# A change to a kernel

A Trainium2 kernel in Tile. Each change is traced through the code before it is run; then its result is given, and at the end why.

## The inputs

From the reference program:

~~~python
D_MODEL = 1024
BATCH = 1
SEQ = 1024
DEPTH = 1
CTX_LEN = 256
GRID_W = 64
D_CONV = 1024
CONV_W = 3
N_Q_HEADS = 8
N_KV_HEADS = 2
HEAD_DIM = 128
GROUP = N_Q_HEADS // N_KV_HEADS
ROPE_THETA = 10000.0
D_FF = 2816
Q_BLOCK = 128
EPS = 1e-6
N_MOD = 9
Q_W = N_Q_HEADS * HEAD_DIM
KV_W = N_KV_HEADS * HEAD_DIM
PIECE_WIDTHS = (D_CONV, D_CONV, D_CONV, Q_W, KV_W, KV_W, 2 * D_MODEL)
D_IN = int(sum(PIECE_WIDTHS))
SPLITS = tuple(int(s) for s in np.cumsum(PIECE_WIDTHS)[:-1])
kernel_name = "hybrid_shortconv_gqa_macaron_dit_layer"
_drawn_inputs = setup_inputs
def setup_inputs(seed: int = 0) -> dict:
    key = jax.random.key(seed)
    ks = jax.random.split(key, 24)
    def nrm(k, shape, scale):
        return jax.random.normal(k, shape, jnp.float32) * scale
    def gain(k, shape):
        return 1.0 + 0.1 * jax.random.normal(k, shape, jnp.float32)
    L = DEPTH
    return {
        "x": nrm(ks[0], (BATCH, SEQ, D_MODEL), 1.0),
        "c": nrm(ks[1], (BATCH, D_MODEL), 1.0),
        "ctx": nrm(ks[2], (BATCH, CTX_LEN, D_MODEL), 1.0),
        "c_ctx": nrm(ks[3], (D_MODEL,), 1.0),
        "w_mod": nrm(ks[4], (L, D_MODEL, N_MOD * D_MODEL), 0.5 * D_MODEL ** -0.5),
        "b_mod": nrm(ks[5], (L, N_MOD * D_MODEL), 0.02),
        "norm1_g": gain(ks[6], (L, D_MODEL)),
        "norm2_g": gain(ks[7], (L, D_MODEL)),
        "norm3_g": gain(ks[8], (L, D_MODEL)),
        "ffn1_w_in": nrm(ks[9], (L, D_MODEL, 2 * D_FF), D_MODEL ** -0.5),
        "ffn1_w_out": nrm(ks[10], (L, D_FF, D_MODEL), D_FF ** -0.5),
        "w_in": nrm(ks[11], (L, D_MODEL, D_IN), D_MODEL ** -0.5),
        "conv_w": nrm(ks[12], (L, CONV_W, D_CONV), CONV_W ** -0.5),
        "q_norm_g": gain(ks[13], (L, HEAD_DIM)),
        "k_norm_g": gain(ks[14], (L, HEAD_DIM)),
        "w_branch_conv": nrm(ks[15], (L, D_CONV, D_MODEL), D_CONV ** -0.5),
        "w_branch_attn": nrm(ks[16], (L, Q_W, D_MODEL), Q_W ** -0.5),
        "w_out": nrm(ks[17], (L, D_MODEL, D_MODEL), D_MODEL ** -0.5),
        "ffn2_w_in": nrm(ks[18], (L, D_MODEL, 2 * D_FF), D_MODEL ** -0.5),
        "ffn2_w_out": nrm(ks[19], (L, D_FF, D_MODEL), D_FF ** -0.5),
        "final_g": gain(ks[20], (D_MODEL,)),
    }
def setup_inputs(seed=0):
    import zlib
    import numpy as np
    out = dict(_drawn_inputs(seed))
    spreads = {}
    factors = {'ctx': 8.0,
     'c_ctx': 5.192,
     'b_mod': 2.722,
     'norm1_g': 3.453,
     'norm3_g': 4.015,
     'q_norm_g': 8.0,
     'k_norm_g': 8.0}
    for name, (base, spread) in spreads.items():
        noise = np.random.default_rng([zlib.crc32(name.encode()), seed]).standard_normal(out[name].shape)
        drawn = base * np.exp(spread * noise) if base else spread * noise
        out[name] = __import__('jax').numpy.asarray(drawn.astype(out[name].dtype))
    for name, factor in factors.items():
        out[name] = (out[name] * factor).astype(out[name].dtype)
    return out
~~~

## The kernel

This version passes the check below.

~~~python
import math
from contextlib import ExitStack
import concourse.bass as bass
import concourse.tile as tile
from concourse import mybir
from concourse._compat import with_exitstack
from concourse.masks import make_identity
F32 = mybir.dt.float32
F32R = mybir.dt.float32r
I32 = mybir.dt.int32
AF = mybir.ActivationFunctionType
ALU = mybir.AluOpType
AX = mybir.AxisListType
PSUM = bass.MemoryType.PSUM
DRAM = bass.MemoryType.DRAM
P = 128
D = 1024
KD = D // P
L = 1024
CT = 256
FF = 2816
NH = FF // P
HD = 128
NQ = 8
NKV = 2
EPS = 1e-6
SCALE = HD ** -0.5
D_IN = 6656
O_BG, O_CG, O_VC, O_Q, O_K, O_V, O_GC, O_GA = 0, 1024, 2048, 3072, 4096, 4352, 4608, 5632
C0, C1, CC = ("l", 0, 512), ("l", 512, 512), ("c", 0, CT)
A_BUFS = 38
W_BUFS = 4
AHEAD = 2
SLOT = 1024
@with_exitstack
def tile_dit_layer(
    ctx: ExitStack,
    tc: tile.TileContext,
    x: bass.AP,
    c: bass.AP,
    ctxt: bass.AP,
    c_ctx: bass.AP,
    w_mod: bass.AP,
    b_mod: bass.AP,
    norm1_g: bass.AP,
    norm2_g: bass.AP,
    norm3_g: bass.AP,
    ffn1_w_in: bass.AP,
    ffn1_w_out: bass.AP,
    w_in: bass.AP,
    conv_w: bass.AP,
    q_norm_g: bass.AP,
    k_norm_g: bass.AP,
    w_bc: bass.AP,
    w_ba: bass.AP,
    w_out: bass.AP,
    ffn2_w_in: bass.AP,
    ffn2_w_out: bass.AP,
    final_g: bass.AP,
    rope: bass.AP,
    out: bass.AP,
):
    nc = tc.nc
    act, dve, pool, pe, sp = nc.scalar, nc.vector, nc.gpsimd, nc.tensor, nc.sync
    const = ctx.enter_context(tc.tile_pool(name="const", bufs=1))
    apool = ctx.enter_context(tc.tile_pool(name="apool", bufs=A_BUFS))
    wpool = ctx.enter_context(tc.tile_pool(name="wpool", bufs=5))
    tpool = ctx.enter_context(tc.tile_pool(name="tpool", bufs=9))
    spool = ctx.enter_context(tc.tile_pool(name="spool", bufs=4))
    psum = ctx.enter_context(tc.tile_pool(name="psum", bufs=4, space=PSUM))
    dram = ctx.enter_context(tc.tile_pool(name="dram", bufs=1, space=DRAM))
    n_tiles = [0]
    def uniq(s):
        n_tiles[0] += 1
        return f"{s}_{n_tiles[0]}"
    def atile(name, shape=(P, SLOT), dt=F32):
        return apool.tile(list(shape), dt, tag="A", name=uniq(name))
    def ttile(name, n=512, dt=F32):
        t = tpool.tile([P, 512], dt, tag="t", name=uniq(name))
        return t[:, :n]
    def small(name, n, dt=F32):
        return spool.tile([P, n], dt, tag=f"s{n}_{name}", name=uniq(name))
    def ps_s(n=512):
        return psum.tile([P, 512], F32, tag="s", name=uniq("ps"), bufs=5)[:, :n]
    def ps_t(n=512):
        return psum.tile([P, 512], F32, tag="t", name=uniq("pt"), bufs=2)[:, :n]
    def ps_o(n=512):
        return psum.tile([P, 512], F32, tag="o", name=uniq("po"), bufs=1)[:, :n]
    strict = [False]
    def matmul(out, w, x, start, stop, pinned=False):
        inst = pe.matmul(out, w, x, start=start, stop=stop)
        if pinned or strict[0]:
            tc.keep_in_program_order(inst)
    def transpose(out, in_, pinned=False):
        n = in_.shape[0]
        inst = pe.transpose(out, in_, ident[:n, :n])
        if pinned or strict[0]:
            tc.keep_in_program_order(inst)
    ident = const.tile([P, P], F32, name="ident")
    make_identity(nc, ident[:])
    ones = const.tile([P, 1], F32, name="ones")
    dve.memset(ones[:], 1.0)
    ones_r = const.tile([P, 1], F32R, name="ones_r")
    act.copy(out=ones_r[:], in_=ones[:])
    cols = const.tile([P, P], F32, name="cols")
    bcol = const.tile([P, 72], F32, name="bcol")
    voff, n_vec = {}, [0]
    def load_vectors(group, rows):
        raw = const.tile([P, P], F32, name=f"vraw{group}")
        r0 = 0
        for name, v in rows:
            n = v.shape[0] // P
            sp.dma_start(out=raw[r0 : r0 + n, :], in_=v.rearrange("(a b) -> a b", b=P))
            voff[name] = n_vec[0] + r0
            r0 += n
        pv = ps_t(r0)
        transpose(pv, raw[:r0, :])
        dst = bcol[:] if group == "b" else cols[:, n_vec[0] : n_vec[0] + r0]
        dve.tensor_copy(out=dst, in_=pv)
        n_vec[0] += r0 if group != "b" else 0
    load_vectors(0, [("c", c[0]), ("cc", c_ctx)])
    def col(name, k=0):
        o = voff[name] + k
        return cols[:, o : o + 1]
    silu_c = const.tile([P, 16], F32, name="silu_c")
    act.activation(out=silu_c[:], in_=cols[:, :16], func=AF.Silu)
    modl = const.tile([P, 72], F32, name="modl")
    modc = const.tile([P, 40], F32, name="modc")
    def split(src, hi, lo, lo_eng=None, hi_eng=None):
        if hi_eng is dve:
            dve.tensor_copy(out=hi, in_=src)
        else:
            act.copy(out=hi, in_=src)
        (lo_eng or dve).tensor_sub(out=lo, in0=src, in1=hi.bitcast(F32))
    def load_w(src, shape, lo_eng=None):
        raw = wpool.tile([P, SLOT], F32, tag="raw", name=uniq("raw"), bufs=3)
        hi = wpool.tile([P, SLOT], F32R, tag="wh", name=uniq("wh"), bufs=W_BUFS)
        lo = wpool.tile([P, SLOT], F32R, tag="wl", name=uniq("wl"), bufs=W_BUFS)
        a, b = shape
        sp.dma_start(out=raw[:].rearrange("p (a b) -> p a b", a=a), in_=src)
        split(raw[:], hi[:], lo[:], lo_eng)
        v = lambda t: t[:].rearrange("p (a b) -> p a b", a=a)
        return v(hi), v(lo)
    def load_cols(w, o, lo_eng=None):
        return load_w(w[:, o : o + P].rearrange("(k p) n -> p k n", p=P), (KD, P), lo_eng)
    def load_rows(w, r, lo_eng=None):
        return load_w(w[r : r + P, :].rearrange("p (k n) -> p k n", n=P), (KD, P), lo_eng)
    def mm3(ps, terms, k0=0, k1=None):
        last = len(terms) - 1
        for i, (wh, wl, xh, xl) in list(enumerate(terms))[k0:k1]:
            matmul(ps, wh, xh, start=(i == 0), stop=False)
            matmul(ps, wh, xl, start=False, stop=False)
            matmul(ps, wl, xh, start=False, stop=(i == last))
    def mm3_together(groups, tick):
        half = len(groups[0][1]) // 2
        for k in range(half):
            for ps, terms in groups:
                mm3(ps, terms, k, k + 1)
            tick()
        for ps, terms in groups:
            mm3(ps, terms, half)
            tick()
    def rsqrt_cols(a, n):
        y = small("rs_y", n)
        t = small("rs_t", n)
        dve.tensor_scalar(
            out=y[:].bitcast(I32), in0=a.bitcast(I32), scalar1=-0.5, scalar2=1597463007.0,
            op0=ALU.mult, op1=ALU.add,
        )
        for _ in range(3):
            dve.scalar_tensor_tensor(out=t[:], in0=y[:], scalar=-0.5, in1=y[:], op0=ALU.mult, op1=ALU.mult)
            dve.tensor_mul(out=t[:], in0=t[:], in1=a)
            dve.scalar_tensor_tensor(out=y[:], in0=t[:], scalar=1.5, in1=y[:], op0=ALU.add, op1=ALU.mult)
        return y
    def rstd_cols(acc, n, dim):
        nt = n // P
        pss = ps_t(nt)
        for j in range(nt):
            matmul(pss[:, j : j + 1], acc[:, j * P : (j + 1) * P], ones[:], start=True, stop=True, pinned=True)
        a = small("rs_a", nt)
        dve.tensor_scalar(out=a[:], in0=pss, scalar1=dim * EPS, scalar2=None, op0=ALU.add)
        return rsqrt_cols(a[:], nt)
    def bcast(y, n):
        pr = ps_t(n)
        for j in range(n // P):
            transpose(pr[:, j * P : (j + 1) * P], y[:, j : j + 1].to_broadcast([P, P]), pinned=True)
        return pr
    def later_mod(m, quick=False):
        nv = 2 if m < 5 else 1
        b = bcol[:, m * 8 : (m + 1) * 8]
        for half in range(2):
            accs = [ttile(f"macc{v}") for v in range(nv)]
            o = m * D + half * 512
            for k in range(KD):
                if not quick:
                    raw = ttile("rawm")
                    sp.dma_start(out=raw, in_=w_mod[0, k * P : (k + 1) * P, o : o + 512])
                else:
                    if k % 2 == 0:
                        raw2 = atile("rawm", (P, 2, 512))
                        sp.dma_start(
                            out=raw2[:], in_=w_mod[0, k * P : (k + 2) * P, o : o + 512].rearrange("(a p) n -> p a n", p=P)
                        )
                    raw = raw2[:, k % 2]
                for v in range(nv):
                    s = silu_c[:, v * 8 + k : v * 8 + k + 1]
                    if k == 0:
                        dve.tensor_scalar(out=accs[v], in0=raw, scalar1=s, scalar2=None, op0=ALU.mult)
                    elif m in (0, 2) and v == 1:
                        t = ttile("mprod")
                        act.activation(out=t, in_=raw, func=AF.Copy, scale=s)
                        pool.tensor_add(out=accs[v], in0=accs[v], in1=t)
                    else:
                        dve.scalar_tensor_tensor(
                            out=accs[v], in0=raw, scalar=s, in1=accs[v], op0=ALU.mult, op1=ALU.add
                        )
                yield
            if quick:
                pm = ps_t(8)
                for v, mod in enumerate((modl, modc)):
                    for j in range(4):
                        i = v * 4 + j
                        matmul(pm[:, i : i + 1], accs[v][:, j * P : (j + 1) * P], ones[:], start=True, stop=True)
                    o = m * 8 + half * 4
                    dve.tensor_add(out=mod[:, o : o + 4], in0=pm[:, v * 4 : v * 4 + 4], in1=bcol[:, o : o + 4])
                yield
                continue
            for v, mod in enumerate((modl, modc)[:nv]):
                ah, al = ttile("acch", dt=F32R), ttile("accl", dt=F32R)
                split(accs[v], ah, al)
                pm = ps_t()
                matmul(pm[:1], ones_r[:], ah, start=True, stop=False)
                matmul(pm[:1], ones_r[:], al, start=False, stop=True)
                row = ttile("mrow")
                act.copy(out=row[:1], in_=pm[:1])
                mcol = small("mcol", 4)
                for j in range(4):
                    sp.dma_start(out=mcol[:, j : j + 1], in_=row[:1, j * P : (j + 1) * P])
                h = slice(half * 4, half * 4 + 4)
                dve.tensor_add(out=mod[:, m * 8 + half * 4 : m * 8 + half * 4 + 4], in0=mcol[:], in1=b[:, h])
            yield
    def load_mods_now(m):
        sc = silu_c[:].rearrange("p (v k) -> p k v", k=KD)
        pm = ps_t(16)
        for half in range(2):
            pr = ps_s()
            for kk in range(KD // 2):
                raw = atile("rawm")
                rv = raw[:].rearrange("p (a b) -> p a b", a=2)
                o = m * D + half * 512
                sp.dma_start(
                    out=rv,
                    in_=w_mod[0, kk * 256 : (kk + 1) * 256, o : o + 512].rearrange("(a p) n -> p a n", p=P),
                )
                for a in range(2):
                    k = 2 * kk + a
                    matmul(pr[:2], sc[:, k], rv[:, a, :], start=(k == 0), stop=(k == KD - 1))
            row = ttile("mrow")
            act.copy(out=row[:2], in_=pr[:2])
            for j in range(4):
                i = 2 * (half * 4 + j)
                transpose(pm[:, i : i + 2], row[:2, j * P : (j + 1) * P])
        pv2 = pm.rearrange("p (k v) -> p v k", v=2)
        for v, mod in enumerate((modl, modc)):
            dve.tensor_add(out=mod[:, m * 8 : (m + 1) * 8], in0=pv2[:, v], in1=bcol[:, m * 8 : (m + 1) * 8])
    def norm_gain(name, m, gname):
        g = {}
        for s, mod in (("l", modl), ("c", modc)):
            if s == "c" and m >= 5:
                continue
            t = const.tile([P, 8], F32, name=f"{name}_{s}")
            dve.tensor_scalar(
                out=t[:], in0=mod[:, (m + 1) * 8 : (m + 2) * 8], scalar1=1.0, scalar2=math.sqrt(D),
                op0=ALU.add, op1=ALU.mult,
            )
            o = voff[gname]
            dve.tensor_mul(out=t[:], in0=t[:], in1=cols[:, o : o + 8])
            g[s] = t
        return g
    def half_gate(name, m):
        g = {}
        for s, mod in (("l", modl), ("c", modc)):
            if s == "c" and m >= 5:
                continue
            t = const.tile([P, 8], F32, name=f"{name}_{s}")
            dve.tensor_scalar(out=t[:], in0=mod[:, m * 8 : (m + 1) * 8], scalar1=0.5, scalar2=None, op0=ALU.mult)
            g[s] = t
        return g
    class Stream:
        def __init__(self, name, dt, n_lat=KD, ctx_too=True):
            self.lat = [atile(f"{name}l{k}", dt=dt) for k in range(n_lat)]
            self.ctx = [atile(f"{name}c{k}", dt=dt) for k in range(2)] if ctx_too else None
        def __call__(self, k, ch):
            s, o, n = ch
            if s == "l":
                return self.lat[k][:, o : o + n]
            return self.ctx[k // 4][:, (k % 4) * CT : (k % 4 + 1) * CT]
    def sum_squares(xs, ch):
        n = ch[2]
        acc, acc2 = ttile("sq_acc", n), ttile("sq_acc2", n)
        for k in range(KD):
            sq = (acc, acc2)[k] if k < 2 else ttile("sq", n)
            act.activation(out=sq, in_=xs(k, ch), func=AF.Square)
            if k >= 2:
                a, eng = ((acc, dve), (acc2, pool))[k % 2]
                eng.tensor_add(out=a, in0=a, in1=sq)
        dve.tensor_add(out=acc, in0=acc, in1=acc2)
        return acc
    def modulated_norm(xs, hh, hl, ch, gain, mod, m):
        s, o, n = ch
        y = rstd_cols(sum_squares(xs, ch), n, D)
        yield
        pr = bcast(y, n)
        for k in range(KD):
            if k == KD // 2:
                yield
            t = ttile("nt", n)
            dve.tensor_mul(out=t, in0=xs(k, ch), in1=pr)
            dve.tensor_scalar(
                out=t, in0=t, scalar1=gain[s][:, k : k + 1], scalar2=mod[s][:, m * 8 + k : m * 8 + k + 1],
                op0=ALU.mult, op1=ALU.add,
            )
            split(t, hh(k, ch), hl(k, ch), dve if k % 3 == 0 else pool)
        yield
    mods = {"l": modl, "c": modc}
    def run(steps, n=None):
        if n is None:
            for _ in steps:
                pass
        else:
            for _ in range(n):
                next(steps, None)
    def ffn(xs, hh, hl, w_i, w_o, gate, chunks, tick, last_chunks=None, after=lambda ch, d: None, ws0=None):
        for pr in range(NH // 2):
            js = (2 * pr, 2 * pr + 1)
            hid, ws, slots = {}, {}, {}
            def terms(j, i, ch):
                wh, wl = ws[j][i]
                return [(wh[:, k], wl[:, k], hh(k, ch), hl(k, ch)) for k in range(KD)]
            def hidden(j, ch, pa, pb):
                n = ch[2]
                if n == CT:
                    if "c" not in slots:
                        slots["c"] = atile("hidc", (P, 4, CT), F32R)
                    g = slots["c"][:, 2 * (j % 2) : 2 * (j % 2) + 2]
                else:
                    g = atile("hid", (P, 2, 512), F32R)[:]
                hid[j, ch] = g
                sa = ttile("sa", n)
                act.activation(out=sa, in_=pa, func=AF.Silu)
                dve.tensor_mul(out=sa, in0=sa, in1=pb)
                split(sa, g[:, 0], g[:, 1])
            def products(j, ch):
                pa, pb = ps_s(ch[2]), ps_s(ch[2])
                mm3(pa, terms(j, 0, ch))
                tick(pr)
                mm3(pb, terms(j, 1, ch))
                hidden(j, ch, pa, pb)
                tick(pr)
            def weights(j):
                ws[j] = load_cols(w_i, j * P), load_cols(w_i, FF + j * P)
            if pr == 0:
                ws.update(ws0 or {})
                for j in js:
                    if j not in ws:
                        weights(j)
                for ch in chunks:
                    if ch == C0:
                        pab = [ps_s() for _ in range(4)]
                        mm3_together([(pab[i], terms(js[i // 2], i % 2, ch)) for i in range(4)], lambda: tick(0))
                        for i, j in enumerate(js):
                            hidden(j, ch, pab[2 * i], pab[2 * i + 1])
                    else:
                        for j in js:
                            products(j, ch)
            else:
                for j in js:
                    weights(j)
                    for ch in chunks:
                        products(j, ch)
            wo = [load_rows(w_o, j * P) for j in js]
            for ch in chunks if pr < NH // 2 - 1 or last_chunks is None else last_chunks:
                s, o, n = ch
                full = ch if s == "c" else (C0, C1)[o // 512]
                a = o - full[1]
                for d in range(KD):
                    po = ps_s(n)
                    mm3(po, [
                        (
                            wo[i][0][:, d], wo[i][1][:, d],
                            hid[j, full][:, 0, a : a + n], hid[j, full][:, 1, a : a + n],
                        )
                        for i, j in enumerate(js)
                    ])
                    dve.scalar_tensor_tensor(
                        out=xs(d, ch), in0=po, scalar=gate[s][:, d : d + 1], in1=xs(d, ch),
                        op0=ALU.mult, op1=ALU.add,
                    )
                    if pr == NH // 2 - 1:
                        after(ch, d)
    xs = Stream("x", F32)
    def fetch_tokens(ch):
        s, o, n = ch
        src = x[0] if s == "l" else ctxt[0]
        toks = []
        for j in range(n // P):
            t = atile("xtok")
            sp.dma_start(out=t[:], in_=src[o + j * P : o + (j + 1) * P, :])
            toks.append(t)
        return toks
    def turn_tokens(ch, toks):
        n = ch[2]
        for k in range(KD):
            pt = ps_t(n)
            for j, t in enumerate(toks):
                transpose(pt[:, j * P : (j + 1) * P], t[:, k * P : (k + 1) * P])
            (act.copy if k % 2 else dve.tensor_copy)(out=xs(k, ch), in_=pt)
    strict[0] = True
    load_vectors("b", [("b", b_mod[0])])
    load_mods_now(1)
    t0 = fetch_tokens(C0)
    load_vectors(1, [
        ("g1", norm1_g[0]), ("g2", norm2_g[0]), ("g3", norm3_g[0]), ("gf", final_g), ("qg", q_norm_g[0]),
        ("kg", k_norm_g[0]), ("w0", conv_w[0, 0]), ("w1", conv_w[0, 1]), ("w2", conv_w[0, 2]),
    ])
    gain1 = norm_gain("gain1", 0, "g1")
    w0 = {0: (load_cols(ffn1_w_in[0], 0), load_cols(ffn1_w_in[0], FF))}
    turn_tokens(C0, t0)
    h_hi, h_lo = Stream("h1h", F32R), Stream("h1l", F32R)
    norm0, norm1, normc = (modulated_norm(xs, h_hi, h_lo, ch, gain1, mods, 0) for ch in (C0, C1, CC))
    run(norm0, 1)
    shift1 = later_mod(0, True)
    run(shift1, KD + 1)
    run(norm0, 1)
    t1 = fetch_tokens(C1)
    run(shift1, KD)
    w0[1] = load_cols(ffn1_w_in[0], P), load_cols(ffn1_w_in[0], FF + P)
    tx = fetch_tokens(CC)
    gate1 = {}
    def all_later_mods():
        yield from later_mod(2)
        gate1.update(half_gate("gate1", 2))
        for m in range(3, 9):
            yield from later_mod(m)
    steps, ticks = all_later_mods(), [0]
    def tick1(pr):
        ticks[0] += 1
        t = ticks[0]
        if t == 2:
            turn_tokens(C1, t1)
        elif t == 4:
            run(norm1, 1)
            run(shift1)
            run(norm0)
        elif t == 5:
            run(norm1)
        elif t == 6:
            turn_tokens(CC, tx)
        elif t == 7:
            run(normc, 1)
        elif t == 8:
            run(normc)
        if t >= 5:
            run(steps, 1 if pr else 2)
        if t == 10:
            strict[0] = False
    gain2 = {}
    h2_hi, h2_lo = Stream("h2h", F32R), Stream("h2l", F32R)
    xd = dram.tile([KD, P, L], F32, name="xd")
    zd = dram.tile([KD, P, L], F32, name="zd")
    gd = dram.tile([KD, P, L], F32, name="gd")
    def second_norms():
        for ch in (C0, C1, CC):
            yield from modulated_norm(xs, h2_hi, h2_lo, ch, gain2, mods, 3)
            if ch[0] == "l":
                for k in range(KD):
                    sp.dma_start(out=xd[k, :, ch[1] : ch[1] + 512], in_=xs(k, ch))
    norms2, ticks2 = second_norms(), [0]
    def after1(ch, d):
        if ch == C1 and d == KD - 1:
            run(steps)
            gain2.update(norm_gain("gain2", 3, "g2"))
            run(norms2, 1)
        if ch == CC and d == KD - 1:
            run(norms2, 2)
    ffn(xs, h_hi, h_lo, ffn1_w_in[0], ffn1_w_out[0], gate1, (C0, C1, CC), tick1, after=after1, ws0=w0)
    h_hi, h_lo = h2_hi, h2_lo
    def tick2():
        ticks2[0] += 1
        if ticks2[0] in (3, 9):
            run(norms2, 1)
        if ticks2[0] in (5, 11):
            run(norms2, 3)
    wi = w_in[0]
    def terms(w, ch):
        return [(w[0][:, k], w[1][:, k], h_hi(k, ch), h_lo(k, ch)) for k in range(KD)]
    def proj(ps, w, ch):
        mm3(ps, terms(w, ch))
    y_hi = [None] * KD
    y_lo = [None] * KD
    for i in range(KD):
        wc, wv = (load_cols(wi, o + i * P) for o in (O_CG, O_VC))
        wb = load_cols(wi, O_BG + i * P, pool if i == 0 else dve)
        u = atile("u")
        pbs = []
        for ch in (C0, C1):
            pc, pv_, pb = ps_s(), ps_s(), ps_s()
            if i == 0:
                mm3_together([(pc, terms(wc, ch)), (pv_, terms(wv, ch)), (pb, terms(wb, ch))], tick2)
            else:
                proj(pc, wc, ch)
                proj(pv_, wv, ch)
                proj(pb, wb, ch)
            cg = ttile("cg")
            act.copy(out=cg, in_=pc)
            dve.tensor_mul(out=u[:, ch[1] : ch[1] + 512], in0=cg, in1=pv_)
            pbs.append(pb)
        if i == 0:
            run(norms2)
        y_hi[i], y_lo[i] = atile("yh", dt=F32R), atile("yl", dt=F32R)
        for ch, pb in zip((C0, C1), pbs):
            o = ch[1]
            y = ttile("y")
            dve.tensor_scalar(out=y, in0=u[:, o : o + 512], scalar1=col("w1", i), scalar2=None, op0=ALU.mult)
            for j in (0, 2):
                a, b = max(o, 1 - j), min(o + 512, L + 1 - j)
                ya = y[:, a - o : b - o]
                dve.scalar_tensor_tensor(
                    out=ya, in0=u[:, a + j - 1 : b + j - 1], scalar=col(f"w{j}", i), in1=ya, op0=ALU.mult, op1=ALU.add
                )
            dve.tensor_mul(out=y, in0=y, in1=pb)
            split(y, y_hi[i][:, o : o + 512], y_lo[i][:, o : o + 512])
    for j in range(KD):
        wb, wg = load_cols(w_bc[0], j * P), load_cols(wi, O_GC + j * P)
        for ch in (C0, C1):
            o = ch[1]
            pz, pg = ps_s(), ps_s()
            mm3(pz, [
                (wb[0][:, k], wb[1][:, k], y_hi[k][:, o : o + 512], y_lo[k][:, o : o + 512]) for k in range(KD)
            ])
            proj(pg, wg, ch)
            sg = ttile("sg")
            act.activation(out=sg, in_=pg, func=AF.Sigmoid)
            dve.tensor_mul(out=sg, in0=sg, in1=pz)
            sp.dma_start(out=zd[j, :, o : o + 512], in_=sg)
    def load_256(o):
        return [
            load_w(wi[h * 512 : (h + 1) * 512, o : o + 256].rearrange("(k p) n -> p k n", p=P), (4, 256))
            for h in range(2)
        ]
    def proj_256(ps, w, ch, o):
        mm3(ps, [
            (h_hi(k, ch)[:, o : o + P], h_lo(k, ch)[:, o : o + P], w[k // 4][0][:, k % 4], w[k // 4][1][:, k % 4])
            for k in range(KD)
        ])
    vw = load_256(O_V)
    v_hi = [atile("vh", (P, 4, 256), F32R) for _ in range(2)]
    v_lo = [atile("vl", (P, 4, 256), F32R) for _ in range(2)]
    v_ctx = atile("vc", (P, 4, 256), F32R)
    def v_tile(kt):
        if kt < 2:
            return v_ctx[:, kt], v_ctx[:, 2 + kt]
        return v_hi[(kt - 2) // 4][:, (kt - 2) % 4], v_lo[(kt - 2) // 4][:, (kt - 2) % 4]
    for kt in range(10):
        ch = CC if kt < 2 else C0 if kt < 6 else C1
        o = (kt if kt < 2 else (kt - 2) % 4) * P
        pv_ = ps_s(256)
        proj_256(pv_, vw, ch, o)
        split(pv_, *v_tile(kt))
    rope_t = [atile("rope", (P, KD, HD)) for _ in range(2)]
    for i in range(2):
        sp.dma_start(out=rope_t[i][:], in_=rope[i])
    hg = const.tile([P, 2, HD], F32, name="hg")
    pg = ps_t(2 * P)
    for i, (name, f) in enumerate((("qg", math.sqrt(HD) * SCALE), ("kg", math.sqrt(HD)))):
        transpose(pg[:, i * P : (i + 1) * P], col(name).to_broadcast([P, P]))
        dve.tensor_scalar(out=hg[:, i], in0=pg[:, i * P : (i + 1) * P], scalar1=f, scalar2=None, op0=ALU.mult)
    def heads2(w, ch, g, dst):
        s, o, n = ch
        nt = n // P
        xt, ss = [], small("ss", 2 * nt)
        for b in range(nt // 2):
            ps = ps_s()
            for t in range(2):
                proj_256(ps[:, t * 256 : (t + 1) * 256], w, ch, (2 * b + t) * P)
            xb, sq = ttile("xb"), ttile("hsq")
            act.copy(out=xb, in_=ps)
            for i in range(4):
                act.activation(
                    out=sq[:, i * HD : (i + 1) * HD], in_=xb[:, i * HD : (i + 1) * HD], func=AF.Square,
                    accum_out=ss[:, 4 * b + i : 4 * b + i + 1],
                )
            xt.append(xb)
        yield
        a = small("ssa", 2 * nt)
        dve.tensor_scalar(out=a[:], in0=ss[:], scalar1=HD * EPS, scalar2=None, op0=ALU.add)
        y = rsqrt_cols(a[:], 2 * nt)
        for b, xb in enumerate(xt):
            for i in range(4):
                xi = xb[:, i * HD : (i + 1) * HD]
                dve.scalar_tensor_tensor(
                    out=xi, in0=xi, scalar=y[:, 4 * b + i : 4 * b + i + 1], in1=hg[:, g], op0=ALU.mult, op1=ALU.mult
                )
            if s == "c":
                continue
            sw = ttile("hsw")
            for t in range(2):
                tt = o // P + 2 * b + t
                part = lambda a: a[:, t * 256 : (t + 1) * 256].rearrange("p (h a b f) -> p h a b f", h=2, a=2, b=2)
                for half in range(2):
                    tab = rope_t[1][:, tt].rearrange("p (a b f) -> p a b f", a=2, b=2)[:, None, :, half]
                    pool.tensor_mul(
                        out=part(sw)[:, :, :, half], in0=part(xb)[:, :, :, 1 - half],
                        in1=tab.to_broadcast([P, 2, 2, 32]),
                    )
                xv = xb[:, t * 256 : (t + 1) * 256].rearrange("p (h d) -> p h d", h=2)
                dve.tensor_mul(out=xv, in0=xv, in1=rope_t[0][:, tt][:, None].to_broadcast([P, 2, HD]))
            dve.tensor_add(out=xb, in0=xb, in1=sw)
        yield
        for h in range(2):
            pt = ps_t(n)
            for j in range(nt):
                src = xt[j // 2][:, (j % 2) * 256 + h * HD : (j % 2) * 256 + (h + 1) * HD]
                transpose(pt[:, j * P : (j + 1) * P], src, pinned=True)
            dst(h, pt)
        yield
    k_lat = [[atile("kl", dt=F32R) for _ in range(2)] for _ in range(NKV)]
    k_ctx = atile("kc", (P, 4, CT), F32R)
    q_f = []
    def heads():
        w = load_256(O_K)
        yield heads2(w, CC, 1, lambda h, pt: split(pt, k_ctx[:, 2 * h], k_ctx[:, 2 * h + 1]))
        for ch in (C0, C1):
            yield heads2(w, ch, 1, lambda h, pt, ch=ch: split(
                pt, *(t[:, ch[1] : ch[1] + 512] for t in k_lat[h])
            ))
        for i in range(NQ // 2):
            w = load_256(O_Q + i * 256)
            q2 = [atile("q") for _ in range(2)]
            q_f.extend(q2)
            for ch in (C0, C1):
                yield heads2(w, ch, 0, lambda h, pt, q2=q2, ch=ch: act.copy(
                    out=q2[h][:, ch[1] : ch[1] + 512], in_=pt
                ))
    def attn_gate(j, between=lambda: None):
        wg = load_cols(wi, O_GA + j * P)
        for ch in (C0, C1):
            between()
            o = ch[1]
            pg = ps_s()
            proj(pg, wg, ch)
            sg = ttile("sg")
            act.activation(out=sg, in_=pg, func=AF.Sigmoid)
            sp.dma_start(out=gd[j, :, o : o + 512], in_=sg)
    before = iter(())
    for h in heads():
        run(before, 1)
        run(h, 1)
        run(before)
        before = h
    run(before, 1)
    attn_gate(0)
    run(before)
    for j in range(1, KD - 2):
        attn_gate(j)
    o_hi = [None] * NQ
    o_lo = [None] * NQ
    class Unit:
        def __init__(self, hd, ch):
            self.hd, self.ch, self.g = hd, ch, hd // (NQ // NKV)
        def begin(self):
            o = self.ch[1]
            self.qs = wpool.tile([P, 2, 512], F32R, tag="wl", name=uniq("qs"), bufs=W_BUFS)
            split(q_f[self.hd][:, o : o + 512], self.qs[:, 0], self.qs[:, 1])
            self.pc = atile("pc", (P, 4, CT))
            self.pl = []
            self.rsum = small("rsum", 4)
        def scores(self, qt):
            g = self.g
            qh, ql = (self.qs[:, i, qt * P : (qt + 1) * P] for i in range(2))
            if qt % 2 == 0:
                self.sx = ps_s()
            sx = self.sx[:, (qt % 2) * CT : (qt % 2 + 1) * CT]
            parts = [(self.pc[:, qt], sx)]
            mm3(sx, [(qh, ql, k_ctx[:, 2 * g], k_ctx[:, 2 * g + 1])])
            m3, nm, rs = small("m3", 3), small("nm", 1), small("rs", 3)
            dve.reduce_max(out=m3[:, 0:1], in_=sx, axis=AX.X)
            if self.hd == 0 and self.ch[1] == 0 and qt < 2:
                pl = wpool.tile([P, SLOT], F32, tag="raw", name=uniq("pl"), bufs=3)
            else:
                pl = atile("pl")
            self.pl.append(pl)
            for j in range(2):
                ps = ps_s()
                kh, kl = (t[:, j * 512 : (j + 1) * 512] for t in k_lat[g])
                mm3(ps, [(qh, ql, kh, kl)])
                dve.reduce_max(out=m3[:, j + 1 : j + 2], in_=ps, axis=AX.X)
                parts.append((pl[:, j * 512 : (j + 1) * 512], ps))
            dve.tensor_reduce(out=nm[:], in_=m3[:], axis=AX.X, op=ALU.max, negate=True)
            for j, (dst, ps) in enumerate(parts):
                act.activation(out=dst, in_=ps, func=AF.Exp, bias=nm[:], accum_out=rs[:, j : j + 1])
            dve.reduce_sum(out=self.rsum[:, qt : qt + 1], in_=rs[:], axis=AX.X)
        def turn(self, kt):
            pt = ps_t()
            for qt in range(4):
                src = self.pc[:, qt, kt * P : (kt + 1) * P] if kt < 2 else self.pl[qt][:, (kt - 2) * P : (kt - 1) * P]
                transpose(pt[:, qt * P : (qt + 1) * P], src)
            pts = wpool.tile([P, 2, 512], F32R, tag="wh", name=uniq("pts"), bufs=W_BUFS)
            split(pt, pts[:, 0], pts[:, 1])
            return pts
        def values(self, kt, pts):
            if kt == 0:
                self.po = ps_o()
            po = self.po
            vh, vl = (v[:, self.g * HD : (self.g + 1) * HD] for v in v_tile(kt))
            matmul(po, vh, pts[:, 0], start=(kt == 0), stop=False)
            matmul(po, vh, pts[:, 1], start=False, stop=False)
            matmul(po, vl, pts[:, 0], start=False, stop=(kt == 9))
        def output(self):
            rinv, of = small("rinv", 4), ttile("of")
            if self.ch[1] == 0:
                o_hi[self.hd], o_lo[self.hd] = atile("oh", dt=F32R), atile("ol", dt=F32R)
            dve.reciprocal(out=rinv[:], in_=self.rsum[:])
            pr = ps_t()
            for qt in range(4):
                transpose(pr[:, qt * P : (qt + 1) * P], rinv[:, qt : qt + 1].to_broadcast([P, P]))
            act.copy(out=of, in_=self.po)
            dve.tensor_mul(out=of, in0=of, in1=pr)
            o = self.ch[1]
            split(of, o_hi[self.hd][:, o : o + 512], o_lo[self.hd][:, o : o + 512])
        def second(self):
            turned = {}
            for kt in range(10 + AHEAD):
                if kt < 10:
                    turned[kt] = self.turn(kt)
                if kt >= AHEAD:
                    self.values(kt - AHEAD, turned.pop(kt - AHEAD))
                yield
            self.output()
    m_hi = [atile("mh", dt=F32R) for _ in range(KD)]
    m_lo = [atile("ml", dt=F32R) for _ in range(KD)]
    wa = {}
    def merge(j, ch):
        if j not in wa:
            wa[j] = load_cols(w_ba[0], j * P)
        w, o = wa[j], ch[1]
        ga, z = ttile("ga"), ttile("z")
        sp.dma_start(out=ga, in_=gd[j, :, o : o + 512])
        sp.dma_start(out=z, in_=zd[j, :, o : o + 512])
        ps = ps_s()
        mm3(ps, [
            (w[0][:, k], w[1][:, k], o_hi[k][:, o : o + 512], o_lo[k][:, o : o + 512]) for k in range(KD)
        ])
        dve.tensor_mul(out=ga, in0=ga, in1=ps)
        dve.tensor_add(out=ga, in0=ga, in1=z)
        split(ga, m_hi[j][:, o : o + 512], m_lo[j][:, o : o + 512])
    units = [Unit(hd, ch) for hd in range(NQ) for ch in (C0, C1)]
    u = units[0]
    u.begin()
    first_scores = iter(range(4))
    for j in (KD - 2, KD - 1):
        attn_gate(j, lambda: u.scores(next(first_scores)))
    for u in units[1:]:
        before = units[units.index(u) - 1].second()
        u.begin()
        for qt in range(4):
            u.scores(qt)
            run(before, 3)
        run(before)
    before = units[-1].second()
    run(before, 4)
    merge(0, C0)
    run(before, 4)
    merge(1, C0)
    run(before)
    for j in range(KD):
        for ch in (C0, C1):
            if (j, ch) not in ((0, C0), (1, C0)):
                merge(j, ch)
    xs = Stream("x2", F32, ctx_too=False)
    gain3 = norm_gain("gain3", 6, "g3")
    gate3 = half_gate("gate3", 8)
    h_hi, h_lo = Stream("h3h", F32R, ctx_too=False), Stream("h3l", F32R, ctx_too=False)
    first = modulated_norm(xs, h_hi, h_lo, C0, gain3, mods, 6)
    for d0 in range(0, KD, 4):
        ws = [load_cols(w_out[0], d * P) for d in range(d0, d0 + 4)]
        for d in range(d0, d0 + 4):
            sp.dma_start(out=xs.lat[d][:], in_=xd[d])
        for ch in (C0, C1):
            o = ch[1]
            for d in range(d0, d0 + 4):
                w = ws[d - d0]
                ps = ps_s()
                mm3(ps, [
                    (w[0][:, k], w[1][:, k], m_hi[k][:, o : o + 512], m_lo[k][:, o : o + 512]) for k in range(KD)
                ])
                dve.scalar_tensor_tensor(
                    out=xs(d, ch), in0=ps, scalar=modl[:, 40 + d : 41 + d], in1=xs(d, ch), op0=ALU.mult, op1=ALU.add
                )
                if ch == C1 and d == 5:
                    run(first, 1)
                if ch == C1 and d == 6:
                    run(first)
    rest, ticks = modulated_norm(xs, h_hi, h_lo, C1, gain3, mods, 6), [0]
    def tick3(pr):
        ticks[0] += 1
        if ticks[0] == 3:
            run(rest, 1)
        if ticks[0] == 5:
            run(rest)
    gf = const.tile([P, 8], F32, name="gfin")
    dve.tensor_scalar(
        out=gf[:], in0=cols[:, voff["gf"] : voff["gf"] + 8], scalar1=math.sqrt(D), scalar2=None, op0=ALU.mult
    )
    def final(ch):
        s, o, n = ch
        acc = sum_squares(xs, ch)
        yk = []
        for k in range(KD):
            y = atile("yf")
            act.activation(out=y[:, :n], in_=xs(k, ch), func=AF.Copy, scale=gf[:, k : k + 1])
            yk.append(y)
        rstd = rstd_cols(acc, n, D)
        yield
        for j in range(n // P):
            ot = atile("ot")
            for half in range(2):
                pt = ps_s()
                for i in range(4):
                    transpose(pt[:, i * P : (i + 1) * P], yk[half * 4 + i][:, j * P : (j + 1) * P])
                oh = ot[:, half * 512 : (half + 1) * 512]
                if half:
                    act.activation(out=oh, in_=pt, func=AF.Copy, scale=rstd[:, j : j + 1])
                else:
                    dve.tensor_scalar(out=oh, in0=pt, scalar1=rstd[:, j : j + 1], scalar2=None, op0=ALU.mult)
            sp.dma_start(out=out[0, o + j * P : o + (j + 1) * P, :], in_=ot[:])
    last_chunks = (C0, ("l", 512, 256), ("l", 768, 256))
    finals = [final(ch) for ch in last_chunks]
    def after2(ch, d):
        if ch == last_chunks[1] and d == KD - 1:
            run(finals[0], 1)
        if ch == last_chunks[2] and d == KD // 2:
            run(finals[0])
            run(finals[1], 1)
    ffn(xs, h_hi, h_lo, ffn2_w_in[0], ffn2_w_out[0], gate3, (C0, C1), tick3, last_chunks, after2)
    run(finals[1])
    run(finals[2])
_INS = [
    "x", "c", "ctx", "c_ctx", "w_mod", "b_mod", "norm1_g", "norm2_g", "norm3_g", "ffn1_w_in", "ffn1_w_out",
    "w_in", "conv_w", "q_norm_g", "k_norm_g", "w_branch_conv", "w_branch_attn", "w_out", "ffn2_w_in",
    "ffn2_w_out", "final_g",
]
_OUTS = [((1, 1024, 1024), "float32")]
def _rope_tables():
    import numpy as np
    n_freq = HD // 4
    inv = (np.float32(10000.0) ** (-np.arange(n_freq, dtype=np.float32) / np.float32(n_freq))).astype(np.float32)
    pos = np.stack([np.arange(L) // 64, np.arange(L) % 64]).astype(np.float32)
    ang = (pos[:, None, :] * inv[None, :, None]).astype(np.float32)
    cos, sin = np.cos(ang), np.sin(ang)
    cs = np.stack([cos, cos], axis=1).reshape(HD, L)
    sn = np.stack([-sin, sin], axis=1).reshape(HD, L)
    t = np.stack([cs, sn]).astype(np.float32).reshape(2, HD, KD, P)
    return np.ascontiguousarray(t.transpose(0, 3, 2, 1))
def kernel(**inputs):
    import numpy as _np
    import concourse.bacc as _bacc
    import concourse.tile as _tile
    from concourse import mybir as _mybir
    from concourse.bass_utils import run_bass_kernel_spmd as _run
    nc = _bacc.Bacc("TRN2", target_bir_lowering=False, num_devices=1, dynamic_dma_scratch_size=1024)
    arrays, args = {}, []
    for name in _INS:
        a = _np.ascontiguousarray(inputs[name])
        arrays[f"in_{name}_dram"] = a
        args.append(nc.dram_tensor(f"in_{name}_dram", a.shape, _mybir.dt.from_np(a.dtype), kind="ExternalInput").ap())
    a = _rope_tables()
    arrays["in_rope_dram"] = a
    args.append(nc.dram_tensor("in_rope_dram", a.shape, _mybir.dt.from_np(a.dtype), kind="ExternalInput").ap())
    for i, (shape, dtype) in enumerate(_OUTS):
        dt = _mybir.dt.from_np(_np.dtype(dtype))
        args.append(nc.dram_tensor(f"out_{i}_dram", shape, dt, kind="ExternalOutput").ap())
    with _tile.TileContext(nc) as tc:
        tile_dit_layer(tc, *args)
    r = _run(nc, [arrays], core_ids=[0])
    got = tuple(r.results[0][f"out_{i}_dram"] for i in range(len(_OUTS)))
    return got[0]
~~~

## The check

Each version is built for the chip and then run in the instruction-level simulator with its race detector on. The run must end, and the outputs must be finite and agree with the reference within bounds. A version can fail by a data race, a semaphore race, a deadlock, NaN or inf, wrong values, a read of memory that it has not written, or a refusal by the build. The simulator fills memory that was never written with NaN and refuses most reads of bytes that still belong to an earlier tile. Tile gives a tile its slot at its first write; tiles of one tag take their slots in the order in which the code first writes them, while other ready work may be reordered; a deadlock over slots is found when the kernel is built.

## Change 1, to the kernel above

~~~diff
--- before.py
+++ after.py
@@ -185,10 +185,10 @@
         for j in range(n // P):
             transpose(pr[:, j * P : (j + 1) * P], y[:, j : j + 1].to_broadcast([P, P]), pinned=True)
         return pr
-    def later_mod(m, quick=False):
+    def later_mod(m, quick=False, halves=(0, 1)):
         nv = 2 if m < 5 else 1
         b = bcol[:, m * 8 : (m + 1) * 8]
-        for half in range(2):
+        for half in halves:
             accs = [ttile(f"macc{v}") for v in range(nv)]
             o = m * D + half * 512
             for k in range(KD):
@@ -198,7 +198,7 @@
                 else:
                     if k % 2 == 0:
                         raw2 = atile("rawm", (P, 2, 512))
-                        sp.dma_start(
+                        act.dma_start(
                             out=raw2[:], in_=w_mod[0, k * P : (k + 2) * P, o : o + 512].rearrange("(a p) n -> p a n", p=P)
                         )
                     raw = raw2[:, k % 2]
@@ -223,7 +223,7 @@
                         matmul(pm[:, i : i + 1], accs[v][:, j * P : (j + 1) * P], ones[:], start=True, stop=True)
                     o = m * 8 + half * 4
                     dve.tensor_add(out=mod[:, o : o + 4], in0=pm[:, v * 4 : v * 4 + 4], in1=bcol[:, o : o + 4])
-                yield
+                    yield
                 continue
             for v, mod in enumerate((modl, modc)[:nv]):
                 ah, al = ttile("acch", dt=F32R), ttile("accl", dt=F32R)
@@ -248,7 +248,7 @@
                 raw = atile("rawm")
                 rv = raw[:].rearrange("p (a b) -> p a b", a=2)
                 o = m * D + half * 512
-                sp.dma_start(
+                act.dma_start(
                     out=rv,
                     in_=w_mod[0, kk * 256 : (kk + 1) * 256, o : o + 512].rearrange("(a p) n -> p a n", p=P),
                 )
@@ -405,7 +405,7 @@
         toks = []
         for j in range(n // P):
             t = atile("xtok")
-            sp.dma_start(out=t[:], in_=src[o + j * P : o + (j + 1) * P, :])
+            act.dma_start(out=t[:], in_=src[o + j * P : o + (j + 1) * P, :])
             toks.append(t)
         return toks
     def turn_tokens(ch, toks):
@@ -415,6 +415,8 @@
             for j, t in enumerate(toks):
                 transpose(pt[:, j * P : (j + 1) * P], t[:, k * P : (k + 1) * P])
             (act.copy if k % 2 else dve.tensor_copy)(out=xs(k, ch), in_=pt)
+            if k % 2:
+                yield
     strict[0] = True
     load_vectors("b", [("b", b_mod[0])])
     load_mods_now(1)
@@ -425,17 +427,19 @@
     ])
     gain1 = norm_gain("gain1", 0, "g1")
     w0 = {0: (load_cols(ffn1_w_in[0], 0), load_cols(ffn1_w_in[0], FF))}
-    turn_tokens(C0, t0)
+    run(turn_tokens(C0, t0))
     h_hi, h_lo = Stream("h1h", F32R), Stream("h1l", F32R)
     norm0, norm1, normc = (modulated_norm(xs, h_hi, h_lo, ch, gain1, mods, 0) for ch in (C0, C1, CC))
     run(norm0, 1)
-    shift1 = later_mod(0, True)
-    run(shift1, KD + 1)
+    shift = [later_mod(0, True, (half,)) for half in range(2)]
+    run(shift[0], KD + 1)
     run(norm0, 1)
     t1 = fetch_tokens(C1)
-    run(shift1, KD)
+    turn1 = turn_tokens(C1, t1)
+    run(shift[1], KD)
     w0[1] = load_cols(ffn1_w_in[0], P), load_cols(ffn1_w_in[0], FF + P)
     tx = fetch_tokens(CC)
+    turnc = turn_tokens(CC, tx)
     gate1 = {}
     def all_later_mods():
         yield from later_mod(2)
@@ -446,16 +450,19 @@
     def tick1(pr):
         ticks[0] += 1
         t = ticks[0]
-        if t == 2:
-            turn_tokens(C1, t1)
+        if t <= 2:
+            run(turn1, 2)
+        elif t == 3:
+            run(shift[0])
         elif t == 4:
             run(norm1, 1)
-            run(shift1)
+            run(shift[1])
             run(norm0)
         elif t == 5:
             run(norm1)
+            run(turnc, 2)
         elif t == 6:
-            turn_tokens(CC, tx)
+            run(turnc)
         elif t == 7:
             run(normc, 1)
         elif t == 8:
~~~

### Trace

1. The hunks, in the diff's order.
 - `later_mod` gains `halves=(0, 1)`; `for half in halves`.
 - The quick `rawm` load moves from `sp` to `act` (tag "A").
 - In the quick branch `yield` moves in by one level, into `for v, mod in enumerate((modl, modc))`; touches `pm`, a PSUM tile of tag "t" (bufs=2), `modl` and `modc`.
 - `load_mods_now` loads move to `act`.
 - `fetch_tokens` loads move to `act`.
 - `turn_tokens` becomes a generator with a yield after each odd k; each k takes a `ps_t` tile.
 - Setup: `run(turn_tokens(C0, t0))`; `shift1` becomes `shift[0]` and `shift[1]`, one half each; `turn1` and `turnc` are created.
 - `tick1`: turn1 at t=1 and 2, `run(shift[0])` at 3, `run(shift[1])` at 4, turnc at 5 and 6.

2. The DMA moves. Is `act.dma_start` legal for these operands? They are plain float32 copies from DRAM to SBUF, with no cast, no transpose and no PSUM. The Trainium skill's DMA page says that a DMA issued from ACT is a hardware-generated one, as from SP. Completion is not FIFO per issuing engine, but the readers are ordinary tile accesses, for which Tile writes the semaphores. The line `t = atile("xtok")` stays as it was. Closed.

3. `halves`. The non-quick callers, `later_mod(2)` to `later_mod(8)`, take the default and run half 0, then 1. `halves=(half,)` binds the value when the list comprehension calls `later_mod`, so no late binding arises. `shift[0]` covers columns 0..3 of m=0 and `shift[1]` columns 4..7. Closed.

4. Yield counts of one quick half. The k loop gives 8 yields (k=0..7). Then `pm = ps_t(8)` is made, v=0 issues four matmuls into columns 0..3 and a `tensor_add` into `modl`, and yields: the ninth. v=1 issues matmuls into columns 4..7 and the `tensor_add` into `modc`, and yields: the tenth.
 `run(shift[0], KD + 1)` calls `next` nine times, so it stops just after v=0. `run(shift[1], KD)` stops after k=7, before its `pm` exists.
 Do the first norm columns have their shift? `run(norm0, 1)` then does k=0..3 with `mod[s][:, m * 8 + k : ...]`, which are `modl` columns 0..3, written by v=0. That closes it for values.

5. What stays open after the ninth `next`? `pm` has been first written by the v=0 matmuls, so it owns one of the two "t" slots. Its remaining accesses, `matmul(pm[:, i : i + 1], accs[v]...)` for i=4..7 and the v=1 `dve.tensor_add`, are only issued by `run(shift[0])` at t=3. The slot cannot be released before that last `tensor_add`. In the old code the single yield stood after both v, so `pm` was finished at this point.

6. Next "t" tile: `run(norm0, 1)` resumes into `pr = bcast(y, n)`, with `pr = ps_t(n)`. The pss tile of `rstd_cols` has already been read by the `tensor_scalar` into `a`, so it is free. Thus `pr` takes the second slot. This `next` stops at `if k == KD // 2: yield`, with `pr` still to be read for k=4..7. The generator resumes with `run(norm0)` at t=4, so `pr` lives until t=4.
 Held now: slot one by `pm` until t=3, slot two by `pr` until t=4.

7. Which "t" tile comes next? Between here and the first tick are `fetch_tokens(C1)`, `run(shift[1], KD)`, `load_cols` and `fetch_tokens(CC)`; none calls `ps_t`. Inside `ffn` at pr=0, chunk C0 goes through `mm3_together`, with half = 4. At k=0 it issues the four groups into tag "s" tiles, then `tick()`: t=1.
 t=1 meets `if t <= 2: run(turn1, 2)`. turn1 makes `pt = ps_t(n)` for k=0, a third live "t" tile, against bufs=2. Its first write is `transpose(pt[:, j * P : (j + 1) * P], ...)`.

8. Could the v=1 matmuls of `pm` be moved ahead of that transpose, so that the slot frees up? Both go through the wrappers: `if pinned or strict[0]: tc.keep_in_program_order(inst)`. `strict[0] = True` is set before `load_vectors("b", ...)` and only cleared by `if t == 10`. So the t=1 transpose and the t=3 matmuls are both kept in program order, the transpose first. The v=1 matmuls cannot precede it.
 The other slot: `pr` is freed by `dve.tensor_mul(out=t, in0=xs(k, ch), in1=pr)` at k=7. Those are vector operations, not pinned. Could the scheduler pull them forward? The shift of columns 4..7 that the same loop's `tensor_scalar` reads does not stand before the `tensor_mul` itself, but each k takes a `ttile("nt", n)` from tag "t" of `tpool` (nine slots), first written in code order.

9. Follow that escape. Before norm0's k=4..7 "nt" tiles in code order stand `norm1`'s `sq_acc`, `sq_acc2` and `sq` tiles from `run(norm1, 1)` at t=4, also of that tag. Those read `xs(k, C1)`, which the turn1 copies write out of `pt`. The `Square` activations of C1 need all of turn1's `pt` tiles. So `sq_acc` is first written only after the transpose at t=1, and norm0's "nt" tiles for k=4..7 are first written after it. The escape is shut: `pr` cannot be freed before `pt` has a slot.

10. The cycle. The first `pt` of turn1 waits for a "t" slot. `pm`'s slot waits for the v=1 `tensor_add`, which waits for matmuls pinned behind the `pt` transposes. `pr`'s slot waits for k=4..7 of norm0, whose "nt" tiles follow the C1 squares, which wait for turn1. Neither slot can be released. The old code at t=2 held only `pr`, so one slot remained for `pt`.

11. The rest, briefly. At t=5, `run(turnc, 2)` after `run(norm1)` finds norm0 and norm1 both complete, so its `pt` tiles would fit. At t=3, `run(shift[0])` issues v=1 and exhausts. `modc` half 0 is complete before normc at t=7 and t=8. turn1's four yields are at k=1, 3, 5 and 7, and two calls of `run(turn1, 2)` issue all eight k. `xs` is still the first stream when the generators run. None of these adds a fault.

12. Weighing. The values and the new DMA queue hold up, and no unordered access appears, since Tile tracks each tile. The moved `yield` leaves `pm` half consumed across a stretch that needs two more "t" tiles, with two slots in all and the PE order pinned. That does not depend on timing, so the expected failure is a deadlock over PSUM slots found while the kernel is built, at the first transpose of turn1.

Verdict before the run: it deadlocks (chance of passing: 4 in 100).

### Result

The version deadlocked.

~~~text
DeadlockException: Deadlock detected!
Tile raw_322_1484 (needed by I-1487, InstDMACopy from kernel.py::140) is waiting for a slot of tag 'raw' of pool 'wpool' (bufs=3); all of that tag's slots are held by raw_289_1274, raw_292_1280, raw_319_1478.
Tile wh_290_1275 (needed by I-1278, InstTensorCopy from kernel.py::133) is waiting for a slot of tag 'wh' of pool 'wpool' (bufs=4); all of that tag's slots are held by wh_114_429, wh_117_435, wh_32_188, wh_35_194.
Tile pt_145_483 (needed by I-484, InstMatmult from kernel.py::96) is waiting for a slot of tag 't' of pool 'psum' (bufs=2); all of that tag's slots are held by pt_90_349, pt_91_355.
If the tiles on a line above must be live at the same time, raise bufs= for their tag or give some of them another tag.
  line 890, in kernel: with _tile.TileContext(nc) as tc:
~~~

## Trying a fix

Steps 5 to 10 found it. On the message's PSUM line, `pt_90_349` is the quick branch's half-used `pm`, `pt_91_355` is norm0's `pr`, and `pt_145_483` is turn1's first `pt`; bufs=2. A `pm` per v ends before each moved `yield`, so the split across ticks stays.

~~~diff
--- before.py
+++ after.py
@@ -217,6 +217,6 @@
                 yield
             if quick:
-                pm = ps_t(8)
                 for v, mod in enumerate((modl, modc)):
+                    pm = ps_t(8)
                     for j in range(4):
                         i = v * 4 + j
~~~

Each `pm` is now written and read before its `yield`, so at t=1 only `pr` holds a "t" slot and turn1 cycles through the other; at t=3 and t=4 the later `pm` tiles use it too. Each `tensor_add` reads only its own written columns. One `macc1` stays live until t=3, beside the two of the second half: three of nine tpool slots. A fault hidden in the pools or the ACT queue remains possible but unlikely. Chance of passing: 89 in 100.

The patched version passed the check.

The patched version passed the simulator's check; it was not run on a chip. The patch cures the fault for the check: each `pm` is read before its `yield`, with no order added by hand. The split over ticks, the three queue moves and the v=1 work at t=3 all stay. `pr` still lives across a yield until t=4, as before the change, so `turn1` cycles through one slot; the code shows no other place to mend.

## Why change 1 failed

The rule is that a tag's slots bound its live tiles: when all of them are held, a new tile's first write waits until a holder's last use, and no holder can release its slot for it if its last use is ordered behind that write. The slot count, `keep_in_program_order` and the first-write order show it. Before the change the `yield` came after both v, so `pm` was finished. The "wh" holders are `w0` weights, whose remaining matmuls stand behind the stalled transpose.

On a chip. The build stops while the instructions are being ordered, so no program exists and nothing reaches a chip.

The trace in hindsight. Step 5 decided it, with steps 6 to 9, and all of them hold. Step 9's shut escape through the "nt" order is consistent with norm0's `pr` still being held in the message. The failing build left the values and the DMA moves of steps 2 to 4 untested; the patched version keeps both and passed. The "raw" and "wh" waits were not forecast, but they follow from the same stall.

To carry over. When a yield is moved in a generator, list which tiles, in PSUM or SBUF, are still half used at the new stop, and count them against their tag's bufs until the resume, with the pinned PE order and the first-write order of each tag taken into account.
